# A change to a kernel

A Trainium2 kernel in raw Bass. Each change is traced through the code before it is run; then its result is given, and at the end why.

## The inputs

From the reference program:

~~~python
D_MODEL = 1024
BATCH = 1
SEQ = 512
DEPTH = 2
MIX_WIDTH = D_MODEL
GDN_HEADS = 4
GDN_DK = D_MODEL // 8
GDN_DV = D_MODEL // 8
GDN_CONV = 4
GDN_CHUNK = 64
GDN_QK = GDN_HEADS * GDN_DK
GDN_V = GDN_HEADS * GDN_DV
SC_WIDTH = D_MODEL // 4
SC_CONV = 3
DIFF_HEADS = 4
DIFF_DV = D_MODEL // 16
DIFF_DQK = DIFF_DV // 2
DIFF_QK = DIFF_HEADS * 2 * DIFF_DQK
DIFF_V = DIFF_HEADS * DIFF_DV
ATTN_BLOCK = 128
REL_BUCKETS = 32
REL_MAX_DIST = 128
PEER_HEADS = 8
PEER_KEYS = 128
PEER_EXPERTS = PEER_KEYS * PEER_KEYS
PEER_TOPK = 16
PEER_DKEY = D_MODEL // 4
PEER_BLOCK = 128
EPS = 1e-6
IN_SPLITS = (GDN_QK, GDN_QK, GDN_V, GDN_V, GDN_HEADS, GDN_HEADS,
             SC_WIDTH, SC_WIDTH, SC_WIDTH,
             DIFF_QK, DIFF_QK, DIFF_V)
IN_WIDTH = 2 * GDN_QK + 2 * GDN_V + 2 * GDN_HEADS + 3 * SC_WIDTH + 2 * DIFF_QK + DIFF_V
kernel_name = 'hybrid_gdn_shortconv_diffattn_peer'
_drawn_inputs = setup_inputs
def setup_inputs(seed: int = 0) -> dict:
    key = jax.random.key(seed)
    ks = jax.random.split(key, 20)
    f32 = jnp.float32
    def nrm(k, shape, scale):
        return jax.random.normal(k, shape, f32) * scale
    dt = jnp.exp(jax.random.uniform(ks[6], (DEPTH, GDN_HEADS), f32, math.log(1e-3), math.log(1e-1)))
    return {
        'x': nrm(ks[0], (BATCH, SEQ, D_MODEL), 1.0),
        'rel_bias': nrm(ks[1], (REL_BUCKETS, DIFF_HEADS), 0.5),
        'attn_norm': 1.0 + nrm(ks[2], (DEPTH, D_MODEL), 0.02),
        'w_in': nrm(ks[3], (DEPTH, D_MODEL, IN_WIDTH), D_MODEL ** -0.5),
        'gdn_conv': nrm(ks[4], (DEPTH, GDN_CONV, 2 * GDN_QK + GDN_V), GDN_CONV ** -0.5),
        'gdn_a_log': jnp.log(jax.random.uniform(ks[5], (DEPTH, GDN_HEADS), f32, 1.0, 16.0)),
        'gdn_dt_bias': dt + jnp.log(-jnp.expm1(-dt)),
        'gdn_out_norm': 1.0 + nrm(ks[7], (DEPTH, GDN_DV), 0.02),
        'sc_conv': nrm(ks[8], (DEPTH, SC_CONV, SC_WIDTH), SC_CONV ** -0.5),
        'diff_q_norm': 1.0 + nrm(ks[9], (DEPTH, DIFF_DQK), 0.02),
        'diff_k_norm': 1.0 + nrm(ks[10], (DEPTH, DIFF_DQK), 0.02),
        'diff_lambda': nrm(ks[11], (DEPTH, 4, DIFF_DQK), 0.1),
        'diff_subln': 1.0 + nrm(ks[12], (DEPTH, DIFF_DV), 0.02),
        'w_out': nrm(ks[13], (DEPTH, MIX_WIDTH, D_MODEL), MIX_WIDTH ** -0.5),
        'ffn_norm': 1.0 + nrm(ks[14], (DEPTH, D_MODEL), 0.02),
        'peer_wq': nrm(ks[15], (DEPTH, D_MODEL, PEER_HEADS * PEER_DKEY), D_MODEL ** -0.5),
        'peer_keys': nrm(ks[16], (DEPTH, PEER_HEADS, 2, PEER_KEYS, PEER_DKEY // 2), (PEER_DKEY // 2) ** -0.5),
        'peer_u': nrm(ks[17], (DEPTH, PEER_EXPERTS, D_MODEL), D_MODEL ** -0.5),
        'peer_v': nrm(ks[18], (DEPTH, PEER_EXPERTS, D_MODEL), 0.25),
    }
def setup_inputs(seed=0):
    import zlib
    import numpy as np
    out = dict(_drawn_inputs(seed))
    spreads = {}
    factors = {'gdn_out_norm': 3.085, 'diff_q_norm': 3.234, 'diff_k_norm': 3.213, 'diff_subln': 3.407}
    for name, (base, spread) in spreads.items():
        noise = np.random.default_rng([zlib.crc32(name.encode()), seed]).standard_normal(out[name].shape)
        drawn = base * np.exp(spread * noise) if base else spread * noise
        out[name] = jnp.asarray(drawn.astype(out[name].dtype))
    for name, factor in factors.items():
        out[name] = (out[name] * factor).astype(out[name].dtype)
    return out
~~~

## The kernel

This version passes the check below. Parts that the changes do not touch are left out, as marked.

~~~python
import math
from contextlib import ExitStack
import concourse.bass as bass
import numpy as np
from concourse import mybir
P = 128
D = 1024
SEQ = 512
DEPTH = 2
TILES = SEQ // P
PAIRS = DEPTH * TILES
KC = D // P
EPS = 1e-6
GH = 4
TAPS = 4
SC_TAPS = 3
IN_W = 3592
C_Z, C_B, C_A, C_SC, C_DQ, C_DV = 1536, 2048, 2052, 2056, 2824, 3336
BLK = IN_W // 8
BUCKETS = 32
MASK_ROW = BUCKETS
ROWS_OH = 64
MASKED = -1e30
GW = 1024
STRIP = 896
EXPERTS = 16384
TOPK = 16
PH = 8
K = PH * TOPK
UNIT = 4
# ... lines 31 to 34 left out
LEVELS = 7
WSLOTS = 4
W_ITEMS = 28
PG, P_CW, P_SW, P_ON, P_QG, P_SUB, P_NA, P_DT, P_LAM, P_OFF = 0, 2048, 2096, 2102, 2230, 2294, 2358, 2362, 2366, 2367
P_W = 2368
# ... lines 40 to 60 left out
def sequence(plan, first=False):
    out, row, n = [], 0, dict.fromkeys("ULHGCS", 0)
# ... lines 63 to 70 left out
    assert n["U"] == K and n["V"] in (2 * NV + EARLY, 3 * NV) and [n[k] for k in "LHGCS"] == [1, 1, 2, 2, 1] and row % SLOTS == 0
    return out
def rows_of(seq):
    return [(kind, n) for _, kind, n, _ in seq for _ in range({"U": 1, "V": UNIT}.get(kind, 0))]
# ... lines 75 to 77 left out
QUARTER = P // UNIT
WBUFS = 4
AHEAD = 2
BANKS = 4
# ... lines 82 to 90 left out
def build(nc, x, rel_bias, attn_norm, w_in, gdn_conv, gdn_a_log, gdn_dt_bias, gdn_out_norm, sc_conv, diff_q_norm,
          diff_k_norm, diff_lambda, diff_subln, w_out, ffn_norm, peer_wq, peer_keys, peer_u, peer_v,
          bucket_onehot, out, strip_scr, keys_scr, par_scr, proj_scr):
    f32, i32, u32 = mybir.dt.float32, mybir.dt.int32, mybir.dt.uint32
    ALU = mybir.AluOpType
    ACT = mybir.ActivationFunctionType
    AX = mybir.AxisListType.X
    ctx = ExitStack()
    with ctx:
        def sb(name, cols, dt=f32):
            return ctx.enter_context(nc.sbuf_tensor(name, [P, cols], dt))
        def sem(name):
# ... lines 103 to 109 stand in the diff
        proj = sb("proj", IN_W)
        par = sb("par", P_W)
        state = sb("state", GH * P)
        strip = sb("strip", 4 * STRIP)
        keyT = sb("keyT", 2 * SEQ)
        vcache = sb("vcache", TILES * 256)
        ident = sb("ident", P)
        triu = sb("triu", P)
        ones = sb("ones", P)
        lmask = sb("lmask", LEVELS * P)
        iota16 = sb("iota16", TOPK)
# ... lines 121 to 123 left out
        stack = sb("stack", QUARTER)
        wv = sb("wv", WBUFS * UNIT * QUARTER)
        idxU, idxR = sb("idxU", K, i32), sb("idxR", K, i32)
        gateU, hid, coefR = (sb(n, K) for n in ("gateU", "hid", "coefR"))
        small = sb("small", 192)
        spare = sb("spare", BLK)
        ar = sb("arena", 5672)
        work = [ctx.enter_context(nc.psum_tensor(f"work{b}", [P, 512], f32)) for b in range(BANKS)]
# ... lines 132 to 137 stand in the diff
                      "at_ready", "wT_negated", "state_ready", "z_silu", "y_ready", "ysc_ready", "dqk_ready", "kv_stored", "window_ready",
                      "lg_ready", "exp_ready", "attn_ready", "yd_ready",
                      "acc_read", "gb_sig", "stashed0", "stashed1", "stashed2", "proj_loaded"]
        late_names = ["dve_chain", "normed", "par_loaded", "keys_loaded", "gates_arg", "gates_exp", "gelu_ready", "coef_ready"]
# ... lines 142 to 147 left out
        S = Turn([{n: sem(f"{n}_{p}") for n in late_names} for p in range(2)], {n: sem(n) for n in step_names})
        full = Turn([[sem(f"bank_full{b}_{p}") for b in range(BANKS)] for p in range(2)])
        free = Turn([[sem(f"bank_free{b}_{p}") for b in range(BANKS)] for p in range(2)])
# ... lines 151 to 156 left out
        row_in = [sem(f"row{r}") for r in range(SLOTS)]
        usedU, usedV, idx_ready, idxR_ready, blocks_ready = sem("usedU"), sem("usedV"), sem("idx_ready"), sem("idxR_ready"), sem("blocks_ready")
        wrow = [sem(f"weights{i}") for i in range(WSLOTS)]
        w_used = sem("w_used")
        act_end, pe_end, step_go, dve_drained, drained_tick = sem("act_end"), sem("pe_end"), sem("step_go"), sem("dve_drained"), sem("pool_tick")
        out_done, out_ready = sem("out_done"), sem("out_ready")
# ... lines 163 to 169 stand in the diff
        def rep(ap, axis, n):
            s = list(ap.shape)
            return ap.unsqueeze(axis).to_broadcast(s[:axis] + [n] + s[axis:])
        def layer(j):
            return j // TILES
        def cut(ap, size, i):
            return ap[:, bass.ds(i * size, size)]
        conv_x, conv_y, sT, xs, tapv = ar[:, 0:1572], ar[:, 1572:3108], ar[:, 3108:3876], ar[:, 3876:4136], ar[:, 4136:5672]
        sq, kb, qhT, khT, kbT, qgT = ar[:, 0:1024], ar[:, 1024:1536], ar[:, 1536:2048], ar[:, 2048:2560], ar[:, 2560:3072], ar[:, 3072:3584]
        et, lt, xm, mxa = ar[:, 3584:4096], ar[:, 4096:4608], ar[:, 4608:5120], ar[:, 5120:5632]
        mxb, tm = ar[:, 0:512], ar[:, 512:1024]
# ... lines 181 to 183 left out
        nTk = ar[:, 3108:4132]
        win, lgs, aTs, qTa, dsq = ar[:, 0:2048], ar[:, 2048:4096], ar[:, 4096:5120], n2A[:, 0:256], n2A[:, 256:768]
        od, odsq = proj[:, 0:256], proj[:, 256:512]
        keysT, qTp, cand, onehot, junk = ar[:, 0:2048], ar[:, 2048:4096], ar[:, 0:2048], ar[:, 2048:4096], ar[:, 4096:5120]
# ... lines 188 to 191 left out
        ssq, var, sd, rstd = small[:, 0:16], small[:, 16:32], small[:, 32:48], small[:, 48:64]
        beta, xa, g, ga1, ga2 = small[:, 64:68], small[:, 68:72], small[:, 72:76], small[:, 76:80], small[:, 80:84]
        gc, gl, eg, egl, ed, gdif = small[:, 84:88], small[:, 88:92], small[:, 92:96], small[:, 96:100], small[:, 100:104], small[:, 104:108]
        lmax, lneg, lsum, lrec = small[:, 108:116], small[:, 116:124], small[:, 124:132], small[:, 132:140]
        lcoef, ccur, gsum = small[:, 140:144], small[:, 144:145], small[:, 146:154]
        grec, coff = small[:, 154:162], small[:, 162:163]
# ... lines 198 to 202 left out
        def wslot(i, n):
            s = (i % WSLOTS) * 2048
            return wring[:, s:s + 4 * n].rearrange("p (k n) -> p k n", k=4)
# ... lines 206 to 212 left out
        def items_before(t, mode):
            if mode == "solo":
                return W_ITEMS * t
# ... lines 216 to 221 stand in the diff
            return 2 * NV * (t - 1) + q - NV
        def halves(ap, c):
            return ap[:, HALF * c:HALF * c + HALF].rearrange("p (j q) -> p q j", q=UNIT)
        def quarter(i):
            return slice(QUARTER * i, QUARTER * i + QUARTER)
        def columns(c, o):
            return slice(HALF * c + NV * o, HALF * c + NV * o + NV)
        def row_count(t, row, first):
            return 16 * (row // SLOTS + 1 + (0 if first else 2 * K // SLOTS * (t - 1) - UNIT * (NV - EARLY) // SLOTS))
        def unit_of(q):
            return (q - NV) % (2 * NV)
# ... lines 233 to 253 stand in the diff
                        src, n, half, b = w_in_d, BLK, i % 2, i // 2
                    elif i < 20:
                        src, n, half, b = w_out_d, 512, i % 2, (i - 16) // 2
                    else:
# ... lines 258 to 271 stand in the diff
            sp.dma_start(out_d[:, TILES - 1:TILES], h3[:, TILES - 1:TILES]).then_inc(out_done, 16)
            sp.wait_ge(out_done, 32)
        @block.gpsimd
        def _(pool):
            n = [0]
            def link(ins):
                n[0] += 1
                ins.then_inc(pro_pool, 1)
                pool.wait_ge(pro_pool, n[0])
            link(nc.gpsimd.memset(ident[:], 0.0))
# ... lines 282 to 291 stand in the diff
            link(nc.gpsimd.memset(hist[:], 0.0))
            link(nc.gpsimd.memset(shist[:], 0.0))
            link(nc.gpsimd.memset(carry[:], 1.0))
            link(nc.gpsimd.memset(carry[:, TILES - 1:TILES], 0.0))
            def slot_free(t, first, row, before, seen):
                if row >= SLOTS:
                    tt, (kind, n) = t, before[row - SLOTS]
                elif first:
                    return
                else:
                    tt, (kind, n) = t - 1, LAST[row]
                if seen.get((kind, row < SLOTS), -1) >= n:
                    return
                seen[kind, row < SLOTS] = n
# ... lines 306 to 310 left out
            def gather(table, idx, row):
                s = row % SLOTS
                nc.gpsimd.indirect_dma_start(ring[:, s * D:(s + 1) * D], None, table, bass.IndirectOffsetOnAxis(ap=idx, axis=0)).then_inc(row_in[s], 16)
            def step(t, a, gathered, first=False):
                if not gathered:
                    return
                before, seen = rows_of(order(a, first)), {}
                for _, kind, n, row in order(a, first):
                    if kind == "U":
# ... lines 320 to 322 left out
                        slot_free(t, first, row, before, seen)
                        gather(uT, idxU[:, n:n + 1], row)
# ... lines 325 to 334 left out
        def _(act):
# ... lines 336 to 343 left out
            def empty(name, dst, cols, scale=None, src=None):
# ... lines 345 to 347 left out
                nc.scalar.activation(dst, s, ACT.Copy, **kw).then_inc(free[BANK[mode[0]][name][0]], 1)
# ... lines 349 to 355 left out
            def coef_blocks(t, first, q):
# ... lines 357 to 360 left out
                for r in range(UNIT):
                    d, kk = UNIT * (q % WBUFS) + r, UNIT * unit_of(q) + r
                    nc.scalar.activation(wv[:, d * QUARTER:(d + 1) * QUARTER], stack[:], ACT.Copy, scale=coefR[:, kk:kk + 1]).then_inc(blocks_ready, 1)
# ... lines 364 to 366 left out
            def stage_a(j, mix, u):
# ... lines 368 to 377 left out
                mix("n1")
                if lead:
                    act.wait_ge(S["h_copied"], 2)
                    nc.scalar.activation(proj[:, 2048:3072], n2A[:], ACT.Square, accum_out=ssq[:, 0:1]).then_inc(S["ssq_ready"], 1)
# ... lines 382 to 388 left out
                def proj_out(b):
# ... lines 390 to 393 left out
                    if lead:
                        if b >= 3:
                            act.wait_ge(S[f"stashed{b % 3}"], 16 * (b // 3))
                        place = (n2A[:, 0:BLK], n2A[:, BLK:2 * BLK], spare[:])[b % 3]
                        empty(f"pk{b}", place, BLK)
                        act.wait_ge(free[BANK["lead"][f"pk{b}"][0]], BANK["lead"][f"pk{b}"][1])
# ... lines 400 to 407 stand in the diff
                proj_out(4)
                act.wait_ge(S["gate_arg"], 1)
                nc.scalar.activation(beta, proj[:, C_B:C_B + 4], ACT.Sigmoid).then_inc(S["gb_sig"], 1)
                nc.scalar.activation(ga1, ga1, ACT.Exp).then_inc(S["gate_exp"], 1)
# ... lines 412 to 424 left out
                empty("gcum", small[:, 84:92], 8)
                act.wait_ge(S["gc_ready"], 1)
                nc.scalar.activation(eg, gc, ACT.Exp).then_inc(S["eg_ready"], 1)
                nc.scalar.activation(egl, gl, ACT.Exp).then_inc(S["eg_ready"], 1)
                nc.scalar.activation(ed, gdif, ACT.Exp).then_inc(S["eg_ready"], 1)
                act.wait_ge(S["et_arg"], 1)
                nc.scalar.activation(et, et, ACT.Exp).then_inc(S["et_ready"], 1)
                for i in range(3):
                    got(f"cN{i}", proj[:, 512 * i:512 * i + 512])
                mix("cN")
# ... lines 435 to 441 left out
                for m in range(1, LEVELS):
# ... lines 443 to 445 left out
                    if m == LEVELS - 1:
# ... lines 447 to 449 left out
                        kdst = v3(keyT[:], 2, SEQ)[:, :, bass.ds(jj * P, P)]
                        nc.scalar.activation(kdst, v3(w[:, 256:512], 2, P), ACT.Copy).then_inc(free[BANK[mode[0]]["dT"][0]], 1)
                        nc.scalar.activation(vcache[:, bass.ds(jj * 256, 256)], proj[:, C_DV:C_DV + 256], ACT.Copy).then_inc(S["kv_stored"], 1)
# ... lines 453 to 459 left out
                if not u:
                    act.wait_ge(pro_strip, 64)
                for h in range(4):
                    o = h * STRIP + 384
                    jj = j % TILES
                    nc.scalar.activation(win[:, 512 * h:512 * h + 512], strip[:, bass.ds(o - 128 * jj, 512)], ACT.Copy).then_inc(S["window_ready"], 1)
                got("yT", nT[:, 0:512])
                mix("y")
                for h in range(4):
                    for m in range(2):
                        act.wait_ge(S["lg_ready"], 2 * h + m + 1)
                        o = ((h % 2) * 2 + m) * 512
                        nc.scalar.activation(lgs[:, o:o + 512], lgs[:, o:o + 512], ACT.Exp, bias=lneg[:, 2 * h + m:2 * h + m + 1],
# ... lines 473 to 479 left out
                mix("pv3")
                root(4)
                empty("zT", nT[:, 768:1024], 256)
# ... lines 483 to 488 stand in the diff
                nc.scalar.activation(junk, n2A[:], ACT.Square, accum_out=ssq[:, 0:1]).then_inc(S["ssq_ready"], 1)
                root(1)
                if lead:
# ... lines 492 to 502 left out
                for i in range(4):
                    got(f"sc{i}", scores[:, 512 * i:512 * i + 512])
# ... lines 505 to 511 stand in the diff
                    act.wait_ge(S["gates_arg"], c + 1)
                    b = best[:, HALF * c:HALF * c + HALF]
                    nc.scalar.activation(b, b, ACT.Exp).then_inc(S["gates_exp"], 1)
# ... lines 515 to 520 left out
            def finish(t, a):
                if a == "follow":
                    act.wait_ge(S["par_loaded"], 16)
# ... lines 524 to 560 stand in the diff
            def step(t, a, gathered, first=False):
# ... lines 562 to 567 stand in the diff
                        if gathered and where == name and kind == "G":
                            gelu(t, n)
                if a:
                    stage_a(t, mix, gathered)
# ... lines 572 to 576 left out
        def _(pe):
            def fill(name):
# ... lines 579 to 581 left out
                return work[b]
            def filled(name, ins):
                ins.then_inc(full[BANK[mode[0]][name][0]], 1)
# ... lines 585 to 587 left out
            def flip(name, blocks, cols=P):
                w = fill(name)
                for i, s in enumerate(blocks):
                    ins = nc.tensor.transpose(w[:, i * P:(i + 1) * P], s, ident[:])
                filled(name, ins)
            def blocks(ap, n):
                return [ap[:, i * P:(i + 1) * P] for i in range(n)]
            def heads(name, pairs):
                w = fill(name)
                for i, (l, r) in enumerate(pairs):
                    ins = nc.tensor.matmul(w[:, i * P:(i + 1) * P], l, r, start=True, stop=True)
                filled(name, ins)
            def rows_v(t, first, q, row):
                if q == NV and not first:
                    pe.wait_ge(S["acc_read"], 1)
                pe.wait_ge(blocks_ready, UNIT * units_v(t, q + 1))
                for r in range(UNIT):
                    pe.wait_ge(row_in[(row + r) % SLOTS], row_count(t, row + r, first))
                for c in range(2):
                    for r in range(UNIT):
                        d, s = UNIT * (q % WBUFS) + r, (row + r) % SLOTS
                        ins = nc.tensor.matmul(acc[c][quarter(r), :], wv[:, d * QUARTER:(d + 1) * QUARTER], ring[:, s * D + 512 * c:s * D + 512 * c + 512],
                                               start=(unit_of(q) == 0), stop=(unit_of(q) == 2 * NV - 1))
                ins.then_inc(usedV, 1)
            def product(j, names, i0, n):
                for name, left in zip(names, (nT, nTk)):
                    w = fill(name)
                    for half in range(2):
                        i = i0 + half
                        pe.wait_ge(wrow[i % WSLOTS], 16 // WSLOTS * items_before(j, mode[0]) + 16 * ((i - FIRST_ITEM[mode[0]]) // WSLOTS + 1))
                        for k in range(4):
                            kc = 4 * half + k
                            ins = nc.tensor.matmul(w[:, 0:n], left[:, kc * P:(kc + 1) * P], wslot(i, n)[:, k, :], start=(kc == 0), stop=(kc == 7))
                        if name == names[-1]:
                            ins.then_inc(w_used, 1)
                    if name != names[-1]:
                        filled(name, ins)
            def stage_a(j, mix):
# ... lines 626 to 705 left out
                for h in range(GH):
                    s = slice(h * P, (h + 1) * P)
                    nc.tensor.matmul(w[:, s], ttm[:, s], vb[:, s], start=True, stop=False)
                    ins = nc.tensor.matmul(w[:, s], nwT[:, s], state[:, s], start=False, stop=True)
# ... lines 710 to 714 left out
                for h in range(GH):
                    s = slice(h * P, (h + 1) * P)
                    nc.tensor.matmul(w[:, s], qgT[:, s], state[:, s], start=True, stop=False)
                    ins = nc.tensor.matmul(w[:, s], et[:, s], vnew[:, s], start=False, stop=True)
# ... lines 719 to 729 left out
                def values(h):
# ... lines 731 to 735 left out
                    for kt in range(TILES):
                        ins = nc.tensor.matmul(w[:, 0:64], aTs[:, 512 * (h % 2) + kt * P:512 * (h % 2) + (kt + 1) * P],
# ... lines 738 to 759 left out
                for i in range(2):
                    flip(f"mT{i}", blocks(n2A[:, 512 * i:512 * i + 512], 4))
# ... lines 762 to 771 left out
                for i in range(4):
                    out_of(f"qT{i}")
                    heads(f"sc{i}", [(qTp[:, 512 * i + a * P:512 * i + (a + 1) * P], keysT[:, 512 * i + a * P:512 * i + (a + 1) * P]) for a in range(4)])
# ... lines 775 to 804 stand in the diff
            def step(t, a, gathered, first=False):
# ... lines 806 to 811 stand in the diff
                if not a:
                    mix("end")
                    return
# ... lines 815 to 820 left out
        def _(dve):
            count = {}
            V = nc.vector
            def link(ins, signal="dve_chain"):
                if isinstance(signal, str):
                    count[signal] = count.get(signal, 0) + 1
                    signal = (S[signal], count[signal])
                ins.then_inc(signal[0], 1)
                dve.wait_ge(*signal)
            def filled(name, j=None):
# ... lines 831 to 835 left out
                return work[b], (free[b], o)
# ... lines 837 to 840 left out
            def root(n, width):
                V.tensor_scalar(var[:, 0:n], ssq[:, 0:n], 1.0 / width, EPS, ALU.mult, ALU.add).then_inc(S["var_ready"], 1)
# ... lines 843 to 848 left out
            def dot(t, first, kk, row):
                s = row % SLOTS
                dve.wait_ge(row_in[s], row_count(t, row, first))
# ... lines 852 to 854 left out
            def top16(n, w, src, vals, inds, mix, r):
                for part in range(2):
                    o = 8 * part
                    for i in range(n):
                        ins = V.max(out=vals[:, 16 * i + o:16 * i + o + 8], in_=src[:, w * i:w * i + w])
                    link(ins)
                    mix(f"r{r + 3 * part}")
                    for i in range(n):
                        ins = V.max_index(out=inds[:, 16 * i + o:16 * i + o + 8], in_max=vals[:, 16 * i + o:16 * i + o + 8], in_values=src[:, w * i:w * i + w])
# ... lines 864 to 866 left out
                    if part == 0:
                        for i in range(n):
                            ins = V.match_replace(out=src[:, w * i:w * i + w], in_to_replace=vals[:, 16 * i:16 * i + 8],
# ... lines 870 to 872 left out
            def stage_a(j, mix, u, first):
# ... lines 874 to 880 left out
                x3, y3, t3 = v3(conv_x, 12, 131), v3(conv_y, 12, P), v3(tapv, 12, P)
# ... lines 882 to 1059 left out
            def select(c, mix):
# ... lines 1061 to 1091 left out
                link(V.scalar_tensor_tensor(out=ea, in0=ea, scalar=float(P), in1=eb, op0=ALU.mult, op1=ALU.add))
                V.tensor_scalar(part(idxU[:], HALF), ea, coff, None, ALU.add).then_inc(idx_ready, 1)
                dve.wait_ge(S["gates_exp"], c + 1)
                link(V.tensor_reduce(gs, b3, AX, ALU.add))
                link(V.reciprocal(gr, gs))
                link(V.tensor_tensor(v3(part(gateU[:], HALF), PH // 2, TOPK), b3, rep(gr, 2, TOPK), ALU.mult))
                mix(f"r{o + 10}")
            def sums_in(t, q):
                dve.wait_ge(usedV, units_v(t, q))
                hh = cut(hbuf, D, (t - 2) % TILES if q == NV else TILES - 1)
                link(V.tensor_tensor(hh, hh, accs[:], ALU.add), "acc_read")
            def coefs(c):
                dve.wait_ge(S["gelu_ready"], c + 1)
                for q in range(UNIT):
                    for o in range(UNIT):
                        ins = V.tensor_tensor(halves(coefR[:], c)[quarter(o), q, :], hid[quarter(q), columns(c, o)], gateU[quarter(q), columns(c, o)], ALU.mult)
                link(ins, "coef_ready")
            def rows_by_quarter(c):
                for q in range(UNIT):
                    for o in range(UNIT):
                        ins = V.tensor_copy(halves(idxR[:], c)[quarter(o), q, :], idxU[quarter(q), columns(c, o)])
                ins.then_inc(idxR_ready, 1)
# ... lines 1114 to 1120 left out
            def step(t, a, gathered, first=False):
                mode[0] = a
                turn(a, first)
# ... lines 1124 to 1129 stand in the diff
                        if kind == "U":
                            dot(t, first, n, row)
                        if kind == "L":
# ... lines 1133 to 1146 left out
                stage_a(t, mix, gathered, first)
                link(V.tensor_copy(n2U[:], n2A[:]))
                meet(t)
            n = [0]
            def plink(ins):
# ... lines 1152 to 1197 stand in the diff
        "diff_k_norm", "diff_lambda", "diff_subln", "w_out", "ffn_norm", "peer_wq", "peer_keys", "peer_u", "peer_v"]
def _bucket_onehot():
    half = BUCKETS // 2
    d = SEQ - 1 - np.arange(GW)
    n = np.maximum(d, 0)
    large = half + (np.log(np.maximum(n, half).astype(np.float32) / np.float32(half)) / np.float32(math.log(128 / half))
                    * np.float32(BUCKETS - half)).astype(np.int32)
    bucket = np.where(n < half, n, np.minimum(large, BUCKETS - 1))
    bucket = np.where(d >= 0, bucket, MASK_ROW)
    oh = np.zeros((ROWS_OH, GW), np.float32)
    oh[bucket, np.arange(GW)] = 1.0
    return oh
def kernel(**inputs):
# ... lines 1211 to 1216 left out
    for name in _INS + ["bucket_onehot"]:
        a = _np.ascontiguousarray(inputs[name] if name in inputs else _bucket_onehot())
        arrays[f"in_{name}"] = a
        args.append(nc.dram_tensor(f"in_{name}", a.shape, _mybir.dt.from_np(a.dtype), kind="ExternalInput").ap())
    args.append(nc.dram_tensor("out_0", (1, SEQ, D), _mybir.dt.float32, kind="ExternalOutput").ap())
    args.append(nc.dram_tensor("strip_scr", (4, P, GW), _mybir.dt.float32).ap())
    args.append(nc.dram_tensor("keys_scr", (DEPTH, P, 2048), _mybir.dt.float32).ap())
    args.append(nc.dram_tensor("par_scr", (DEPTH, P, P_W), _mybir.dt.float32).ap())
# ... lines 1225 to 1228 left out
~~~

## The check

Each version is built for the chip and then run in the instruction-level simulator with its race detector on. The run must end, and the outputs must be finite and agree with the reference within bounds. A version can fail by a data race, a semaphore race, a deadlock, NaN or inf, wrong values, a read of memory that it has not written, or a refusal by the build. The simulator fills memory that was never written with NaN and refuses most reads of bytes that still belong to an earlier tile.

## Change 1, to the kernel above

~~~diff
--- before.py
+++ after.py
@@ -103,7 +103,8 @@
             return ctx.enter_context(nc.semaphore(name))
         hbuf = sb("hbuf", TILES * D)
         ring = sb("ring", SLOTS * D)
-        preA, preB = ring[:, 0:8 * D], ring[:, 8 * D:16 * D]
+        par1, lam2, taps, sctaps, keys_in = ring[:, 0:P_W], ring[:, 2368:2624], ring[:, 2688:4224], ring[:, 4224:4480], ring[:, 4480:8576]
+        bucket_of, bias_of, bias_wide, sketch, keys_out = ring[:, 8576:9600], ring[:, 9600:9604], ring[:, 9664:10176], ring[:, 10240:10896], ring[:, 12288:16384]
         wring = sb("wring", WSLOTS * 2048)
         nT = sb("nT", D)
         n2A = sb("n2A", D)
@@ -132,6 +133,7 @@
         accs = ctx.enter_context(nc.psum_tensor("accs", [P, D], f32))
         n2U = ctx.enter_context(nc.psum_tensor("n2U", [P, D], f32))
         acc = [accs[:, 512 * c:512 * c + 512] for c in range(2)]
+        idle = acc + [n2U[:, 512 * c:512 * c + 512] for c in range(2)]
         step_names = ["var_ready", "sd_ready", "h_copied", "ssq_ready",
                       "conv_in", "conv_done", "silu_done", "gate_arg", "gate_exp", "gate_ln", "g_ready", "gc_ready",
                       "eg_ready", "et_arg", "et_ready", "qk_scaled", "kb_ready", "qg_ready", "kd_ready", "mx_ready", "TT_ready",
@@ -163,7 +165,7 @@
         pro_load, pro_bias, pro_misc, pro_pool, pro_dve, pro_pe, pro_scr, pro_done = (sem(n) for n in (
             "pro_load", "pro_bias", "pro_misc", "pro_pool", "pro_dve", "pro_pe", "pro_scr", "pro_done"))
         pro_key, pro_keyT, pro_act, pro_exp, pro_lam = (sem(n) for n in ("pro_key", "pro_keyT", "pro_act", "pro_exp", "pro_lam"))
-        pro_strip = sem("pro_strip")
+        pro_strip, pro_gain, pro_taps = sem("pro_strip"), sem("pro_gain"), sem("pro_taps")
         pro_chain, met = sem("pro_chain"), sem("steps_met")
         def v3(ap, b, c):
             return ap.rearrange("p (b c) -> p b c", b=b, c=c)
@@ -216,6 +218,8 @@
             both = 2 * W_ITEMS - FIRST_ITEM["follow"]
             return both // 2 * (t - int(mode == "follow")) + (2 * W_ITEMS - both) + (W_ITEMS if mode == "follow" else 0)
         mode = ["solo"]
+        def par_of(l):
+            return (par[:], par1)[l]
         def order(a, first):
             return ORDER["first" if first else a]
         def units_v(t, q):
@@ -233,21 +237,43 @@
         block = ctx.enter_context(nc.Block())
         @block.sync
         def _(sp):
-            sp.dma_start(hbuf[:].rearrange("p (t d) -> p t d", t=TILES), x[0].rearrange("(t p) d -> p t d", p=P)).then_inc(pro_load, 16)
-            sp.dma_start(preB[0:ROWS_OH, 0:GW], bucket_onehot).then_inc(pro_bias, 16)
-            sp.dma_start(preB[0:BUCKETS, 1024:1028], rel_bias).then_inc(pro_bias, 16)
-            for l in range(DEPTH):
-                o = l * P_W
-                for dst, src in ((PG, attn_norm[l]), (PG + D, ffn_norm[l]), (P_ON, gdn_out_norm[l]), (P_QG, diff_q_norm[l]),
-                                 (P_QG + 32, diff_k_norm[l]), (P_SUB, diff_subln[l]), (P_NA, gdn_a_log[l]), (P_DT, gdn_dt_bias[l]),
-                                 (2 * P_W + l * P - o, diff_lambda[l].rearrange("a b -> (a b)"))):
-                    n = src.shape[0]
-                    sp.dma_start(preA[:, o + dst:o + dst + n], src.partition_broadcast(P)).then_inc(pro_misc, 16)
-            sp.dma_start(preB[0:8, 2048:2048 + 1536], gdn_conv.rearrange("l t c -> (l t) c")).then_inc(pro_misc, 16)
-            sp.dma_start(preA[0:6, 5120:5376], sc_conv.rearrange("l t c -> (l t) c")).then_inc(pro_misc, 16)
-            sp.dma_start(v3(wring[:, 0:4096], 32, P), peer_keys.rearrange("l h p n d -> n (l h p) d")).then_inc(pro_key, 16)
+            h3, x3 = hbuf[:].rearrange("p (t d) -> p t d", t=TILES), x[0].rearrange("(t p) d -> p t d", p=P)
+            sp.dma_start(h3[:, 0:1], x3[:, 0:1]).then_inc(pro_load, 16)
+            sp.dma_start(par[:, PG:PG + D], attn_norm[0].partition_broadcast(P)).then_inc(pro_gain, 16)
+            def load_rest():
+                for l in range(DEPTH):
+                    for d, src in ((PG, attn_norm[l]), (PG + D, ffn_norm[l]), (P_ON, gdn_out_norm[l]), (P_QG, diff_q_norm[l]),
+                                   (P_QG + 32, diff_k_norm[l]), (P_SUB, diff_subln[l]), (P_NA, gdn_a_log[l]), (P_DT, gdn_dt_bias[l])):
+                        if l or d != PG:
+                            n = src.shape[0]
+                            sp.dma_start(par_of(l)[:, d:d + n], src.partition_broadcast(P)).then_inc(pro_misc, 16)
+                    sp.dma_start(lam2[:, l * P:l * P + P], diff_lambda[l].rearrange("a b -> (a b)").partition_broadcast(P)).then_inc(pro_misc, 16)
+                    if l == 0:
+                        sp.dma_start(taps[0:8], gdn_conv.rearrange("l t c -> (l t) c")).then_inc(pro_misc, 16)
+                        sp.dma_start(sctaps[0:6], sc_conv.rearrange("l t c -> (l t) c")).then_inc(pro_misc, 16)
+                sp.dma_start(bucket_of[0:ROWS_OH], bucket_onehot).then_inc(pro_bias, 16)
+                sp.dma_start(bias_of[0:BUCKETS], rel_bias).then_inc(pro_bias, 16)
+                sp.dma_start(v3(keys_in, 32, P), peer_keys.rearrange("l h p n d -> n (l h p) d")).then_inc(pro_key, 16)
+                sp.dma_start(h3[:, 1:TILES], x3[:, 1:TILES]).then_inc(pro_load, 16)
+            def tables():
+                sp.wait_ge(pro_act, 8)
+                for h in range(4):
+                    sp.dma_start(strip_scr[h], keys_out[:, h * GW:(h + 1) * GW]).then_inc(pro_scr, 16)
+                sp.wait_ge(pro_scr, 16 * 4)
+                for h in range(4):
+                    src = strip_scr[h].rearrange("p n -> (p n)")[127:127 + P * (GW - 1)].rearrange("(p n) -> p n", n=GW - 1)[:, 0:STRIP]
+                    sp.dma_start(strip[:, h * STRIP:(h + 1) * STRIP], src).then_inc(pro_strip, 16)
+                sp.wait_ge(pro_done, 1)
+                sp.dma_start(par_scr[1], par1).then_inc(pro_scr, 16)
+                sp.wait_ge(pro_keyT, 8)
+                for l in range(DEPTH):
+                    sp.dma_start(keys_scr[l], keys_out[:, 2048 * l:2048 * l + 2048]).then_inc(pro_scr, 16)
             def weights(j, mode, first=False):
                 for i in range(FIRST_ITEM[mode], W_ITEMS):
+                    if first and i == WSLOTS:
+                        load_rest()
+                    if first and i == 20:
+                        tables()
                     if not (first and i < WSLOTS):
                         sp.wait_ge(w_used, items_before(j, mode) + (i - FIRST_ITEM[mode] - WSLOTS + 1))
                     if i < 16:
@@ -258,14 +284,12 @@
                         src, n, half, b = wq_d, 512, i % 2, (i - 20) // 2
                     sp.dma_start(wslot(i, n), src[bass.ds(layer(j), 1), :, 4 * half:4 * half + 4, n * b:n * b + n].rearrange("o p k n -> p (o k) n")
                                  ).then_inc(wrow[i % WSLOTS], 16)
-            sp.wait_ge(pro_keyT, 8)
             weights(0, "solo", True)
             weights(1, "solo")
             with sp.Fori(2, PAIRS - 1, 2) as j:
                 weights(j, "lead")
                 weights(j + 1, "follow")
             out_d = out[0].rearrange("(t p) d -> p t d", p=P)
-            h3 = hbuf[:].rearrange("p (t d) -> p t d", t=TILES)
             sp.wait_ge(out_ready, 1)
             sp.dma_start(out_d[:, 0:TILES - 1], h3[:, 0:TILES - 1]).then_inc(out_done, 16)
             sp.wait_ge(out_ready, 2)
@@ -282,10 +306,10 @@
             link(nc.gpsimd.affine_select(out=ident[:], in_=ident[:], compare_op=ALU.not_equal, fill=1.0, base=0, pattern=[[-1, P]], channel_multiplier=1))
             link(nc.gpsimd.memset(ones[:], 1.0))
             link(nc.gpsimd.affine_select(out=triu[:], in_=ones[:], compare_op=ALU.is_ge, fill=0.0, base=0, pattern=[[1, P]], channel_multiplier=-1))
-            link(nc.gpsimd.affine_select(out=ar[:, 0:128], in_=ones[:], compare_op=ALU.is_gt, fill=0.0, base=0, pattern=[[1, P]], channel_multiplier=-1))
-            link(nc.gpsimd.iota(ar[:, 128:256].bitcast(i32), [[1, P]], base=0, channel_multiplier=0))
-            link(nc.gpsimd.iota(ar[:, 256:384].bitcast(i32), [[0, P]], base=0, channel_multiplier=1))
-            link(nc.gpsimd.iota(ar[:, 640:656].bitcast(i32), [[1, TOPK]], base=0, channel_multiplier=0))
+            link(nc.gpsimd.affine_select(out=sketch[:, 0:128], in_=ones[:], compare_op=ALU.is_gt, fill=0.0, base=0, pattern=[[1, P]], channel_multiplier=-1))
+            link(nc.gpsimd.iota(sketch[:, 128:256].bitcast(i32), [[1, P]], base=0, channel_multiplier=0))
+            link(nc.gpsimd.iota(sketch[:, 256:384].bitcast(i32), [[0, P]], base=0, channel_multiplier=1))
+            link(nc.gpsimd.iota(sketch[:, 640:656].bitcast(i32), [[1, TOPK]], base=0, channel_multiplier=0))
             link(nc.gpsimd.memset(keyT[:], 0.0))
             link(nc.gpsimd.memset(vcache[:], 0.0))
             link(nc.gpsimd.memset(state[:], 0.0))
@@ -400,8 +424,6 @@
                         act.dma_start(proj_scr[:, b * BLK:(b + 1) * BLK], place).then_inc(S[f"stashed{b % 3}"], 16)
                 for b in range(4):
                     proj_out(b)
-                if not u:
-                    load_strips()
                 for i in range(3):
                     empty(f"xT{i}", v3(conv_x, 12, 131)[:, 4 * i:4 * i + 4, 3:131], 512, src=lambda w: v3(w[:], 4, P))
                 mix("xT")
@@ -483,6 +505,8 @@
                 mix("op0")
                 mix("op1")
                 act.wait_ge(S["lg_ready"], 8)
+                if not u:
+                    act.wait_ge(pro_scr, 16 * 7)
                 act.dma_start(keysT, keys_scr[bass.ds(layer(j), 1)].rearrange("o p n -> p (o n)")).then_inc(S["keys_loaded"], 16)
                 mix("nm")
                 act.wait_ge(S["h_copied"], {"solo": 2, "lead": 3, "follow": 1}[mode[0]])
@@ -505,7 +529,7 @@
                 mix("sc")
                 if follow:
                     act.wait_ge(S["normed"], 1)
-                    act.dma_start(par[:], par_scr[bass.ds((layer(j + 1)) % DEPTH, 1)].rearrange("o p n -> p (o n)")).then_inc(S["par_loaded"], 16)
+                    act.dma_start(par[:], par_scr[1:2].rearrange("o p n -> p (o n)")).then_inc(S["par_loaded"], 16)
                 for c in range(2):
                     for i in range(8):
                         mix(f"r{11 * c + i}")
@@ -524,37 +548,29 @@
                 act.drain().then_inc(act_end, 1)
                 act.wait_ge(step_go, t + 1)
                 act.sem_inc(met, 1)
-            for h in range(4):
-                for q in range(2):
-                    i = 2 * h + q
+            def exps():
+                act.wait_ge(pro_misc, 16 * 19)
+                for l in range(DEPTH):
+                    na = par_of(l)[:, P_NA:P_NA + 4]
+                    nc.scalar.activation(na, na, ACT.Exp).then_inc(pro_exp, 1)
+                act.wait_ge(pro_lam, 1)
+                nc.scalar.activation(small[:, 0:4], small[:, 0:4], ACT.Exp).then_inc(pro_exp, 1)
+            def strips_out():
+                for i in range(8):
                     act.wait_ge(pro_pe, i + 1)
-                    nc.scalar.activation(preB[:, 4096 + 512 * i:4096 + 512 * i + 512], work[i % 4][:], ACT.Copy).then_inc(pro_act, 1)
-            act.wait_ge(pro_act, 8)
-            for h in range(4):
-                act.dma_start(strip_scr[h], preB[:, 4096 + h * GW:4096 + (h + 1) * GW]).then_inc(pro_scr, 16)
-            for i in range(8):
-                act.wait_ge(pro_pe, 9 + i)
-                dst = preA[:, 5376 + 512 * i:5888 + 512 * i] if i < 4 else preB[:, 512 * (i - 4):512 * (i - 3)] if i < 6 else n2A[:, 512 * (i - 6):512 * (i - 5)]
-                nc.scalar.activation(dst, work[i % 4][:], ACT.Copy).then_inc(pro_keyT, 1)
-            act.wait_ge(pro_keyT, 8)
-            act.wait_ge(pro_misc, 16 * 20)
-            for l in range(DEPTH):
-                o = l * P_W
-                nc.scalar.activation(preA[:, o + P_NA:o + P_NA + 4], preA[:, o + P_NA:o + P_NA + 4], ACT.Exp).then_inc(pro_exp, 1)
-            act.wait_ge(pro_lam, 1)
-            nc.scalar.activation(small[:, 0:4], small[:, 0:4], ACT.Exp).then_inc(pro_exp, 1)
-            act.wait_ge(pro_done, 1)
-            act.dma_start(keys_scr[0], preA[:, 5376:5376 + 2048]).then_inc(pro_scr, 16)
-            act.dma_start(keys_scr[1, :, 0:1024], preB[:, 0:1024]).then_inc(pro_scr, 16)
-            act.dma_start(keys_scr[1, :, 1024:2048], n2A[:]).then_inc(pro_scr, 16)
-            for l in range(DEPTH):
-                act.dma_start(par_scr[l], preA[:, l * P_W:(l + 1) * P_W]).then_inc(pro_scr, 16)
-            nc.scalar.activation(par[:], preA[:, 0:P_W], ACT.Copy)
-            def load_strips():
-                act.wait_ge(pro_scr, 16 * 9)
-                for h in range(4):
-                    src = strip_scr[h].rearrange("p n -> (p n)")[127:127 + P * (GW - 1)].rearrange("(p n) -> p n", n=GW - 1)[:, 0:STRIP]
-                    act.dma_start(strip[:, h * STRIP:(h + 1) * STRIP], src).then_inc(pro_strip, 16)
+                    nc.scalar.activation(keys_out[:, 512 * i:512 * i + 512], idle[i % 4], ACT.Copy).then_inc(pro_act, 1)
+            def keys_back(i0):
+                act.wait_ge(pro_strip, 64)
+                for i in range(i0, i0 + 4):
+                    act.wait_ge(pro_pe, 9 + i)
+                    nc.scalar.activation(keys_out[:, 512 * i:512 * i + 512], idle[i % 4], ACT.Copy).then_inc(pro_keyT, 1)
+            def prepare(name):
+                if name == "pj2":
+                    exps()
+                if name == "cN":
+                    strips_out()
+                if name in ("at1", "at2"):
+                    keys_back(4 * int(name[2]) - 4)
             act.drain().then_inc(act_end, 1)
             act.wait_ge(step_go, 1)
             act.sem_inc(met, 1)
@@ -562,6 +578,8 @@
                 mode[0] = a
                 turn(a, first)
                 def mix(name):
+                    if not gathered:
+                        prepare(name)
                     for where, kind, n, _ in order(a, first):
                         if gathered and where == name and kind == "V":
                             blocks_to(t, first, n)
@@ -775,30 +793,41 @@
                 mix("sc")
                 for i in range(22):
                     mix(f"r{i}")
-            pe.wait_ge(pro_dve, 1)
-            for h in range(4):
-                for q in range(2):
-                    i = 2 * h + q
+            def tap_columns():
+                pe.wait_ge(pro_misc, 16 * 19)
+                for b in range(12):
+                    nc.tensor.transpose(accs[:, b * 8:(b + 1) * 8], taps[0:8, b * P:(b + 1) * P], ident[0:8, 0:8])
+                for b in range(2):
+                    ins = nc.tensor.transpose(accs[:, 128 + b * 8:134 + b * 8], sctaps[0:6, b * P:(b + 1) * P], ident[0:6, 0:6])
+                ins.then_inc(pro_taps, 1)
+            def bias_strips():
+                pe.wait_ge(pro_dve, 1)
+                pe.wait_ge(pro_done, 1)
+                for h in range(4):
+                    for q in range(2):
+                        i = 2 * h + q
+                        if i >= 4:
+                            pe.wait_ge(pro_act, i - 3)
+                        nc.tensor.matmul(idle[i % 4], bias_wide[0:ROWS_OH, h * P:(h + 1) * P], bucket_of[0:ROWS_OH, 512 * q:512 * q + 512],
+                                         start=True, stop=True).then_inc(pro_pe, 1)
+            def key_columns(i0):
+                pe.wait_ge(pro_key, 16)
+                for i in range(i0, i0 + 4):
+                    pe.wait_ge(pro_act, min(8, i + 5))
                     if i >= 4:
-                        pe.wait_ge(pro_act, i - 3)
-                    nc.tensor.matmul(work[i % 4][:], preB[0:ROWS_OH, 1152 + h * P:1152 + (h + 1) * P], preB[0:ROWS_OH, 512 * q:512 * q + 512],
-                                     start=True, stop=True).then_inc(pro_pe, 1)
-            pe.wait_ge(pro_key, 16)
+                        pe.wait_ge(pro_keyT, i - 3)
+                    for a in range(4):
+                        b = 4 * i + a
+                        ins = nc.tensor.transpose(idle[i % 4][:, a * P:(a + 1) * P], keys_in[:, b * P:(b + 1) * P], ident[:])
+                    ins.then_inc(pro_pe, 1)
+            def prepare(name):
+                if name == "pj1":
+                    tap_columns()
+                if name == "cN":
+                    bias_strips()
+                if name in ("at1", "at2"):
+                    key_columns(4 * int(name[2]) - 4)
             pe.wait_ge(pro_pool, 2)
-            pe.wait_ge(pro_misc, 16 * 20)
-            for i in range(8):
-                pe.wait_ge(pro_act, min(8, i + 5))
-                if i >= 4:
-                    pe.wait_ge(pro_keyT, i - 3)
-                for a in range(4):
-                    b = 4 * i + a
-                    ins = nc.tensor.transpose(work[i % 4][:, a * P:(a + 1) * P], wring[:, b * P:(b + 1) * P], ident[:])
-                ins.then_inc(pro_pe, 1)
-            for b in range(12):
-                nc.tensor.transpose(accs[:, b * 8:(b + 1) * 8], preB[0:8, 2048 + b * P:2048 + (b + 1) * P], ident[0:8, 0:8])
-            for b in range(2):
-                ins = nc.tensor.transpose(accs[:, 128 + b * 8:134 + b * 8], preA[0:6, 5120 + b * P:5120 + (b + 1) * P], ident[0:6, 0:6])
-            ins.then_inc(pro_pe, 1)
             pe.drain().then_inc(pe_end, 1)
             pe.wait_ge(step_go, 1)
             pe.sem_inc(met, 1)
@@ -806,6 +835,8 @@
                 mode[0] = a
                 turn(a, first)
                 def mix(name):
+                    if not gathered:
+                        prepare(name)
                     for where, kind, n, row in order(a, first):
                         if gathered and where == name and kind == "V":
                             rows_v(t, first, n, row)
@@ -1124,6 +1155,8 @@
                 count.clear()
                 roots[0] = 0
                 def mix(name):
+                    if not gathered and name == "n1":
+                        prepare()
                     for where, kind, n, row in order(a, first):
                         if not gathered or where != name:
                             continue
@@ -1152,46 +1185,51 @@
                 n[0] += 1
                 ins.then_inc(pro_chain, 1)
                 dve.wait_ge(pro_chain, n[0])
-            plink(V.memset(preB[0:ROWS_OH, 1152:1664], 0.0))
-            plink(V.memset(preB[MASK_ROW:MASK_ROW + 1, 1152:1664], MASKED))
-            dve.wait_ge(pro_bias, 32)
-            V.tensor_copy(v3(preB[0:BUCKETS, 1152:1664], 4, P), rep(preB[0:BUCKETS, 1024:1028], 2, P)).then_inc(pro_dve, 1)
+            def prepare():
+                plink(V.memset(bias_wide[0:ROWS_OH], 0.0))
+                plink(V.memset(bias_wide[MASK_ROW:MASK_ROW + 1], MASKED))
+                strict, col, row, xr, sh = sketch[:, 0:128], sketch[:, 128:256].bitcast(i32), sketch[:, 256:384].bitcast(i32), sketch[:, 384:512].bitcast(i32), sketch[:, 512:640].bitcast(i32)
+                for i in range(UNIT):
+                    V.tensor_copy(stack[quarter(i), :], ident[quarter(i), quarter(i)])
+                plink(V.tensor_copy(iota16[:], sketch[:, 640:656].bitcast(i32)))
+                plink(V.tensor_tensor(xr, col, row, ALU.bitwise_xor))
+                for m in range(LEVELS):
+                    lm = lmask[:, m * P:(m + 1) * P]
+                    plink(V.tensor_scalar(sh, xr, m, None, ALU.logical_shift_right))
+                    plink(V.tensor_scalar(lm, sh, 1.0, None, ALU.is_equal))
+                    plink(V.tensor_tensor(lm, lm, strict, ALU.mult))
+                dve.wait_ge(pro_misc, 16 * 19)
+                for l in range(DEPTH):
+                    dl = lam2[:, l * P:(l + 1) * P]
+                    for i in range(2):
+                        plink(V.tensor_tensor(dl[:, 64 * i:64 * i + 32], dl[:, 64 * i:64 * i + 32], dl[:, 64 * i + 32:64 * i + 64], ALU.mult))
+                        plink(V.tensor_reduce(small[:, 2 * l + i:2 * l + i + 1], dl[:, 64 * i:64 * i + 32], AX, ALU.add))
+                V.memset(small[:, 4:5], 0.0).then_inc(pro_lam, 1)
+                dve.wait_ge(pro_taps, 1)
+                for l in range(DEPTH):
+                    pl = par_of(l)
+                    plink(V.tensor_copy(v3(pl[:, P_CW:P_CW + 48], 12, TAPS), v3(accs[:, 0:96], 12, 8)[:, :, TAPS * l:TAPS * l + TAPS]))
+                    plink(V.tensor_copy(v3(pl[:, P_SW:P_SW + 6], 2, SC_TAPS), v3(accs[:, 128:144], 2, 8)[:, :, SC_TAPS * l:SC_TAPS * l + SC_TAPS]))
+                    plink(V.tensor_scalar(pl[:, P_QG:P_QG + 32], pl[:, P_QG:P_QG + 32], 32 ** -0.5, None, ALU.mult))
+                    init = 0.8 - 0.6 * math.exp(-0.3 * l)
+                    plink(V.tensor_scalar(pl[:, P_SUB:P_SUB + 64], pl[:, P_SUB:P_SUB + 64], 1.0 - init, None, ALU.mult))
+                plink(V.memset(par1[:, P_OFF:P_OFF + 1], float(EXPERTS)))
+                dve.wait_ge(pro_bias, 32)
+                V.tensor_copy(v3(bias_wide[0:BUCKETS], 4, P), rep(bias_of[0:BUCKETS], 2, P)).then_inc(pro_dve, 1)
+                dve.wait_ge(pro_exp, 3)
+                for l in range(DEPTH):
+                    pl = par_of(l)
+                    init = 0.8 - 0.6 * math.exp(-0.3 * l)
+                    lam = pl[:, P_LAM:P_LAM + 1]
+                    plink(V.tensor_scalar(pl[:, P_NA:P_NA + 4], pl[:, P_NA:P_NA + 4], -1.0, None, ALU.mult))
+                    plink(V.tensor_tensor(lam, small[:, 2 * l + 1:2 * l + 2], small[:, 2 * l:2 * l + 1], ALU.subtract))
+                    plink(V.tensor_scalar(lam, lam, -init, None, ALU.add))
+                V.memset(small[:, 5:6], 0.0).then_inc(pro_done, 1)
+                dve.wait_ge(pro_load, 32)
+            plink(V.memset(par[:, P_OFF:P_OFF + 1], 0.0))
             dve.wait_ge(pro_pool, 15)
-            strict, col, row, xr, sh = ar[:, 0:128], ar[:, 128:256].bitcast(i32), ar[:, 256:384].bitcast(i32), ar[:, 384:512].bitcast(i32), ar[:, 512:640].bitcast(i32)
-            for i in range(UNIT):
-                V.tensor_copy(stack[quarter(i), :], ident[quarter(i), quarter(i)])
-            plink(V.tensor_copy(iota16[:], ar[:, 640:656].bitcast(i32)))
-            plink(V.tensor_tensor(xr, col, row, ALU.bitwise_xor))
-            for m in range(LEVELS):
-                lm = lmask[:, m * P:(m + 1) * P]
-                plink(V.tensor_scalar(sh, xr, m, None, ALU.logical_shift_right))
-                plink(V.tensor_scalar(lm, sh, 1.0, None, ALU.is_equal))
-                plink(V.tensor_tensor(lm, lm, strict, ALU.mult))
-            dve.wait_ge(pro_misc, 16 * 20)
-            dve.wait_ge(pro_pe, 17)
-            for l in range(DEPTH):
-                o = l * P_W
-                dl = preA[:, 2 * P_W + l * P:2 * P_W + (l + 1) * P]
-                for i in range(2):
-                    plink(V.tensor_tensor(dl[:, 64 * i:64 * i + 32], dl[:, 64 * i:64 * i + 32], dl[:, 64 * i + 32:64 * i + 64], ALU.mult))
-                    plink(V.tensor_reduce(small[:, 2 * l + i:2 * l + i + 1], dl[:, 64 * i:64 * i + 32], AX, ALU.add))
-                plink(V.tensor_copy(v3(preA[:, o + P_CW:o + P_CW + 48], 12, TAPS), v3(accs[:, 0:96], 12, 8)[:, :, TAPS * l:TAPS * l + TAPS]))
-                plink(V.tensor_copy(v3(preA[:, o + P_SW:o + P_SW + 6], 2, SC_TAPS), v3(accs[:, 128:144], 2, 8)[:, :, SC_TAPS * l:SC_TAPS * l + SC_TAPS]))
-                plink(V.tensor_scalar(preA[:, o + P_QG:o + P_QG + 32], preA[:, o + P_QG:o + P_QG + 32], 32 ** -0.5, None, ALU.mult))
-                init = 0.8 - 0.6 * math.exp(-0.3 * l)
-                plink(V.tensor_scalar(preA[:, o + P_SUB:o + P_SUB + 64], preA[:, o + P_SUB:o + P_SUB + 64], 1.0 - init, None, ALU.mult))
-                plink(V.memset(preA[:, o + P_OFF:o + P_OFF + 1], float(l * EXPERTS)))
-            V.memset(small[:, 4:5], 0.0).then_inc(pro_lam, 1)
-            dve.wait_ge(pro_exp, 3)
-            for l in range(DEPTH):
-                o = l * P_W
-                init = 0.8 - 0.6 * math.exp(-0.3 * l)
-                lam = preA[:, o + P_LAM:o + P_LAM + 1]
-                plink(V.tensor_scalar(preA[:, o + P_NA:o + P_NA + 4], preA[:, o + P_NA:o + P_NA + 4], -1.0, None, ALU.mult))
-                plink(V.tensor_tensor(lam, small[:, 2 * l + 1:2 * l + 2], small[:, 2 * l:2 * l + 1], ALU.subtract))
-                plink(V.tensor_scalar(lam, lam, -init, None, ALU.add))
-            V.memset(small[:, 5:6], 0.0).then_inc(pro_done, 1)
             dve.wait_ge(pro_load, 16)
+            dve.wait_ge(pro_gain, 16)
             meet(-1)
             schedule(dve, step)
 _INS = ["x", "rel_bias", "attn_norm", "w_in", "gdn_conv", "gdn_a_log", "gdn_dt_bias", "gdn_out_norm", "sc_conv", "diff_q_norm",
~~~

### Trace

1. Inventory in diff order.
- Names on `ring`: preA/preB become par1, lam2, taps, sctaps, keys_in, bucket_of, bias_of, bias_wide, sketch, keys_out.
- `idle`: four PSUM banks from accs and n2U.
- New semaphores pro_gain, pro_taps; `par_of`.
- sync: the x load is split in two on pro_load; attn_norm[0] goes straight to par on pro_gain; `load_rest()` at i == 4, `tables()` at i == 20 of the first weights.
- gpsimd: scratch moves from ar to sketch.
- ACT: load_strips removed; a pro_scr wait before the keys load; par reload always from par_scr[1]; exps, strips_out and keys_back hooked on pj2, cN, at1, at2.
- PE: tap_columns, bias_strips and key_columns hooked on pj1, cN, at1, at2.
- DVE: most of the prologue becomes `prepare()` at n1; the prologue now waits pro_load 16 and pro_gain 16.

2. Do the ring views overlap? par1 0..2368, lam2 2368..2624, taps 2688..4224, sctaps 4224..4480, keys_in 4480..8576, bucket_of 8576..9600, bias_of 9600..9604, bias_wide 9664..10176, sketch 10240..10896, keys_out 12288..16384. They are disjoint. No SBUF tensor is added, so space is unchanged.

3. Is pro_misc's new total right? For l = 0: eight vectors less PG is 7, lam2 1, taps and sctaps 2, giving 10. For l = 1: 8 + 1 = 9. The sum is 19, and every waiter uses `16 * 19`, the full total, so no partial count is relied on. pro_bias has two DMAs and a wait of 32; pro_key one and 16; pro_strip four and 64. These agree.

4. pro_scr: `tables()` issues four strip stores (64), then `sp.wait_ge(pro_scr, 16 * 4)` before any later pro_scr DMA is issued, so only those four can meet it. Then par_scr[1] and two key stores bring 7 x 16 = 112, which `act.wait_ge(pro_scr, 16 * 7)` awaits. That line orders keys_scr and par_scr before the loads by ACT, and the ring stores before step 1's gathers.

5. pro_load, run by hand on SP. `sp.dma_start(h3[:, 0:1], x3[:, 0:1]).then_inc(pro_load, 16)` is issued first, then the gain. Inside `weights(0, "solo", True)` the guard `if not (first and i < WSLOTS)` skips the w_used wait for i = 0, 1, 2, 3. At i = 4, `load_rest()` runs before `sp.wait_ge(w_used, ...)`. It issues 19 pro_misc loads, two bias loads, the keys, and last `sp.dma_start(h3[:, 1:TILES], x3[:, 1:TILES]).then_inc(pro_load, 16)`. SP makes no wait at all between the two pro_load DMAs.

6. The waiter is `dve.wait_ge(pro_load, 16)` in the DVE prologue, before `meet(-1)`. Does anything force the first DMA to be the one that supplies the 16? Both may be in flight together. The Trainium skill's DMA page says completion is not FIFO per issuing engine, and that where two DMAs in flight share a semaphore a count can be filled by the later one's engine completions. Both tiles span 128 partitions, so each sends sixteen increments of one from its own engines. A mix of first and second increments can reach 16 while part of h3[:, 0:1] is still landing.

7. Could another wait close it? pro_gain 16 is waited for only after pro_load 16. pro_pool 15 concerns gpsimd. SP is not in the meeting and does not wait on step_go or met before load_rest in the printed lines, and the weights loop's w_used wait stands after load_rest. So the second DMA is not ordered after DVE's wait. The only full wait is `dve.wait_ge(pro_load, 32)` at the end of prepare(), after step 0 has begun to use tile 0 of hbuf. The old code had a single DMA on pro_load, so its 16 was unambiguous. The semaphore wait can be met by different increments.

8. The remaining waits: can they lock? DVE in prepare needs pro_taps (PE at pj1, needing pro_misc only), then pro_exp 3 (ACT at pj2, needing pro_lam, which DVE gives before waiting pro_taps). pro_done then frees PE's bias_strips at cN. SP reaches i = 20 after w_used 15 for i = 19 (1 + 19 - 4 = 16 at most), all from projection items, so w_out's items are already issued before tables() blocks on pro_act, pro_done and pro_keyT. keys_back waits pro_strip 64, which follows strips_out. No cycle shows in the printed lines, though the exact places of n1 and pj1 are partly left out.

9. PSUM idle banks: taps use accs columns 0..143; bias_strips waits pro_done, after DVE's copies out of accs. Its i >= 4 matmuls wait pro_act i - 3. key_columns waits pro_act min(8, i + 5), then pro_keyT i - 3. i = 0: pro_act 5, the fifth strip copy being bank 0's last; i = 3: 8; i = 4: pro_keyT 1. Banks are read before rewriting. keys_out reuse is guarded by pro_strip 64, which follows the completed strip stores.

10. par reload from index 1: follow runs t = 3, 5, 7. The old index gave layer(4) = 1, layer(6) = 1, and layer(8) % 2 = 0 after the last tile, where the value has no later use. The values match; P_OFF is 0 in par and 16384 in par1.

11. small[:, 0:6] in prepare shares columns with ssq. Its uses around n1 are left out, so it decides nothing here.

12. The arithmetic, views and bank handoffs hold. The one fault that stands on every build is pro_load: two unordered DMAs behind a wait for the first 16. The tile 0 read follows, but the ambiguous wait comes first. The forecast is a semaphore race, with a data race on hbuf as the near alternative.

Verdict before the run: it fails with a semaphore race (chance of passing: 10 in 100).

### Result

The version failed with a semaphore race.

~~~text
SemaphoreRace: SP (I-80) increments semaphore 205:pro_load from 16 to 32 and is not ordered after DVE (I-11975)'s wait for it >= 16, which can be met by SP (I-52) (incremented it to 16) and also by this update: on hardware the wait may pass after either.
~~~

## Trying a fix

Steps 5 to 7 found this: the update from 16 to 32 by SP (I-80) is the load of `h3[:, 1:TILES]`, I-52 that of tile 0, and DVE (I-11975) waits for 16. The later load needs its own semaphore, `pro_rest`, so early issue survives.

~~~diff
--- before.py
+++ after.py
@@ -166,5 +166,5 @@
             "pro_load", "pro_bias", "pro_misc", "pro_pool", "pro_dve", "pro_pe", "pro_scr", "pro_done"))
         pro_key, pro_keyT, pro_act, pro_exp, pro_lam = (sem(n) for n in ("pro_key", "pro_keyT", "pro_act", "pro_exp", "pro_lam"))
-        pro_strip, pro_gain, pro_taps = sem("pro_strip"), sem("pro_gain"), sem("pro_taps")
+        pro_strip, pro_gain, pro_taps, pro_rest = sem("pro_strip"), sem("pro_gain"), sem("pro_taps"), sem("pro_rest")
         pro_chain, met = sem("pro_chain"), sem("steps_met")
         def v3(ap, b, c):
@@ -255,5 +255,5 @@
                 sp.dma_start(bias_of[0:BUCKETS], rel_bias).then_inc(pro_bias, 16)
                 sp.dma_start(v3(keys_in, 32, P), peer_keys.rearrange("l h p n d -> n (l h p) d")).then_inc(pro_key, 16)
-                sp.dma_start(h3[:, 1:TILES], x3[:, 1:TILES]).then_inc(pro_load, 16)
+                sp.dma_start(h3[:, 1:TILES], x3[:, 1:TILES]).then_inc(pro_rest, 16)
             def tables():
                 sp.wait_ge(pro_act, 8)
@@ -1226,5 +1226,5 @@
                     plink(V.tensor_scalar(lam, lam, -init, None, ALU.add))
                 V.memset(small[:, 5:6], 0.0).then_inc(pro_done, 1)
-                dve.wait_ge(pro_load, 32)
+                dve.wait_ge(pro_rest, 16)
             plink(V.memset(par[:, P_OFF:P_OFF + 1], 0.0))
             dve.wait_ge(pro_pool, 15)
~~~

Each semaphore now has one DMA and one wait for its full 16, so neither load can stand in for the other. `prepare()` still holds DVE until tiles 1 to 3 are in, before the meeting that ends step 0. One semaphore more should fit, as `pro_load` is number 205 of 256 and few follow. The larger risk is a fault hidden so far, such as `small[:, 0:6]` against `ssq`, or a hook whose place is left out. Chance of passing: 77 in 100.

The patched version passed the check.

The pass confirms that separating the two counts removes the reported race. It also shows that no second fault of the kinds the check looks for was hidden, in the simulator alone, as the patched version was not run on a chip. The patch cures the fault, adds no order, and gives up nothing but one more semaphore. Another place is SP: issuing the second load after the `w_used` wait of item 4 would likely serve, at the cost of its early issue; the lines that would order that count after DVE's wait are partly left out, and this was not run.

## Why change 1 failed

With two DMAs on one semaphore, an increment that a wait did not count is safe only when it is ordered after the wait, or after the increments that the wait counted. The message states the race side of this rule. Before the change a single DMA carried all of `x`, so nothing else could supply its 16.

A chip would be exposed too: by the Trainium skill's DMA page, completion is not FIFO per issuing engine, and a later DMA's increments on a shared semaphore can fill the count. The `pro_load` wait could then pass before tile 0 of `hbuf` has landed (not run).

The trace in hindsight. The forecast was right, and steps 5 to 7 carry it.

Step 8 is false where it says "w_used 15 for i = 19": the formula in its own brackets gives 1 + 19 - 4 = 16. Step 6 says that each tile sends increments "from its own engines"; the skill page puts all DMAs on the same 16.

Step 4's ordering of the ring stores before step 1's gathers and step 8's lack of a cycle lean on left-out lines. The patched version's pass settles both for the simulator, along with step 9's bank handoffs and the use of `small[:, 0:6]` that step 11 left open. Step 12's possible data race on tile 0 is absent from the patched version too, where `pro_load` has one DMA.

To carry over. When one DMA is split into two on the same semaphore, check every wait for less than the full total: unless the second DMA is ordered after that wait, or after the first DMA's completion, its increments can satisfy the wait in place of the first's.
